# A change to a kernel

A Trainium2 kernel in Tile. Each change is traced through the code before it is run; then its result is given, and at the end why.

## The inputs

From the reference program:

~~~python
D_MODEL = 1024
BATCH = 1
SEQ = 512
DEPTH = 2
N_MIXERS = 2
EPS = 1e-6
SSM_EXPAND = 2
SSM_D_INNER = SSM_EXPAND * D_MODEL
SSM_HEAD_DIM = 64
SSM_HEADS = SSM_D_INNER // SSM_HEAD_DIM
SSM_GROUPS = 8
SSM_HEADS_PER_GROUP = SSM_HEADS // SSM_GROUPS
SSM_STATE = 128
SSM_CONV = 4
SSM_CHUNK = 128
SSM_BC_DIM = SSM_GROUPS * SSM_STATE
SSM_CONV_DIM = SSM_D_INNER + 2 * SSM_BC_DIM
SSM_IN_DIM = SSM_D_INNER + SSM_CONV_DIM + SSM_HEADS
ATT_HEAD_DIM = 64
ATT_Q_HEADS = D_MODEL // ATT_HEAD_DIM
ATT_KV_HEADS = 4
ATT_GQA = ATT_Q_HEADS // ATT_KV_HEADS
ATT_WIDTH = ATT_Q_HEADS * ATT_HEAD_DIM
ATT_KV_WIDTH = ATT_KV_HEADS * ATT_HEAD_DIM
ATT_IN_DIM = 2 * ATT_WIDTH + 2 * ATT_KV_WIDTH
WINDOW = 128
ATT_BLOCK = 128
ROPE_THETA = 500000.0
ROPE_DIM = ATT_HEAD_DIM // 4
N_SSM_LAYERS = (DEPTH + 1) // 2
N_ATT_LAYERS = DEPTH // 2
CHUNK = 64
D_CONV = D_MODEL // 2
N_CONV_GROUPS = 4
CONV_WIDTH = 31
D_POOL = D_MODEL // 2
POOL_WINDOWS = (2, 4, 8, 16)
HG_HEADS = 8
HG_DV = HG_DK
def setup_inputs(seed=0):
    out = dict(first_inputs(seed))
    for name, value in second_inputs(seed + 1).items():
        if name != "x":
            out[name + "_2"] = value
    return out
def setup_inputs(seed=0):
    import zlib
    import numpy as np
    out = dict(_drawn_inputs(seed))
    spreads = {}
    factors = {'att_sinks': 6.453,
     'cp_dw_b_2': 8.0,
     'cp_ln_g_2': 3.464,
     'cp_ln_b_2': 8.0,
     'cp_pool_scale_2': 2.769,
     'hg_gn_g_2': 3.843}
    for name, (base, spread) in spreads.items():
        noise = np.random.default_rng([zlib.crc32(name.encode()), seed]).standard_normal(out[name].shape)
        drawn = base * np.exp(spread * noise) if base else spread * noise
        out[name] = __import__('jax').numpy.asarray(drawn.astype(out[name].dtype))
    for name, factor in factors.items():
        out[name] = (out[name] * factor).astype(out[name].dtype)
    return out
~~~

## The kernel

This version passes the check below. Parts that the changes do not touch are left out, as marked.

~~~python
from contextlib import ExitStack
import numpy as np
import concourse.bass as bass
import concourse.tile as tile
from concourse import mybir
from concourse.bass_utils import run_bass_kernel_spmd
F32 = mybir.dt.float32
F32R = mybir.dt.float32r
AF = mybir.ActivationFunctionType
ALU = mybir.AluOpType
AX = mybir.AxisListType
PSUM = bass.MemoryType.PSUM
P = 128
T = 512
NK = 8
NEG = -1.0e30
# ... lines 17 to 23 left out
    def tile(self, shape, dtype, tag, name):
        banks = self.share[tag]
        b = banks[self.turn[tag] % len(banks)]
        self.turn[tag] += 1
        return self.pool.tile(shape, dtype, tag=f"bank{b}", name=name)
# ... lines 29 to 34 left out
        self.cx = cx
# ... lines 36 to 49 left out
        self.cx.nc.sync.dma_start(out=t[:, :n], in_=ap)
# ... lines 51 to 85 left out
def mmk(cx, out, w, nk, xs, k0=0, first=True, last=True, m=P, a=0, half=None):
# ... lines 87 to 92 left out
def outer(cx, outs, ws, xs, half=None):
# ... lines 94 to 97 left out
def split_scaled(cx, hi, lo, x, g):
    nc = cx.nc
    nc.scalar.activation(out=hi, in_=x, func=AF.Copy, scale=g)
# ... lines 101 to 115 left out
def xpair(cx, k):
    hi = cx.cp.tile([P, T], F32R, tag=f"xh{k}", name=f"xh{k}")
    lo = cx.cp.tile([P, T], F32R, tag=f"xl{k}", name=f"xl{k}")
    return hi, lo
class Norm:
    def __init__(self, cx, n, dim, add, apart=True, quick=False):
        self.cx, self.n, self.dim, self.eng, self.apart, self.quick = cx, n, dim, add, apart, quick
# ... lines 123 to 128 left out
        cx, nc = self.cx, self.cx.nc
# ... lines 130 to 143 left out
    def columns(self, x, at, c0, n):
        for c in range(c0, c0 + n):
            self.cx.nc.tensor.matmul(
                out=self.ps[:, at + c : at + c + 1], lhsT=x[:, c * P : (c + 1) * P],
                rhs=self.cx.ones[:, 0:1], start=True, stop=True,
            )
    def begin(self, half=None, tag="mm"):
        cx = self.cx
        c0, n = (0, 4) if half is None else (2 * half, 2)
        self.ps = cx.ps.tile([P, T], F32, tag=tag, name="ss")
# ... lines 154 to 159 left out
        cx, nc = self.cx, self.cx.nc
# ... lines 161 to 168 left out
    def spread(self, half=None, tag="mm"):
        cx = self.cx
        c0, n = (0, 4) if half is None else (2 * half, 2)
        ps2 = cx.ps.tile([P, T], F32, tag=tag, name="rsb")
        for c in range(n):
            cx.nc.tensor.matmul(
                out=ps2[:, c * P : (c + 1) * P], lhsT=self.r[:, c0 + c : c0 + c + 1].to_broadcast([P, P]),
                rhs=cx.ident, start=True, stop=True,
# ... lines 177 to 182 left out
class Normed:
    def __init__(self, cx, gain):
        self.cx, self.gain = cx, gain
        self.xs = [xpair(cx, k) for k in range(NK)]
        self.rs = cx.cp.tile([P, T], F32, tag="rs", name="rs")
        self.norm = Norm(cx, NK, 1024, cx.nc.vector, apart=False)
    def split(self, k, t=slice(0, T)):
        hi, lo = self.xs[k]
        split_scaled(self.cx, hi[:, t], lo[:, t], self.cx.X[k][:, t], self.gain(k))
    def split_all(self):
        for k in range(NK):
            self.split(k)
    def squares(self):
        for k in range(NK):
            self.norm.add(self.cx.X[k])
    def factors(self, tag="mm"):
        self.norm.begin(tag=tag)
        self.norm.sums()
        self.rcol = self.norm.r
    def spread(self, tag="mm"):
        self.cx.nc.scalar.copy(self.rs, self.norm.spread(tag=tag))
def mamba(cx):
    nc, sp = cx.nc, cx.sp
    with ExitStack() as es:
        lp, ps = cx.layer(es, "l0", mm=(0, 1, 2), tr=(3, 4), cb=(5,), seg=(6,), yd=(7,))
        nm = Normed(cx, lambda k: cx.v("pre_norm", k))
        xs, rs = nm.xs, nm.rs
        nm.split_all()
        H2 = 64
        (w,) = cx.w.next()
        ww = list(cx.w.next())
        pd = ps.tile([P, T], F32, tag="mm", name="pd")
        px = ps.tile([P, T], F32, tag="mm", name="pu")
        for k in range(NK):
            mmk(cx, pd[:H2], w, 1, xs, k, k == 0, k == NK - 1, m=H2, a=k)
            mmk(cx, px, ww[0], 1, xs, k, k == 0, k == NK - 1, a=k)
        ww = list(cx.w.next())
        nm.squares()
        nm.factors("tr")
        px1 = ps.tile([P, T], F32, tag="cb", name="pu")
        mmk(cx, px1, ww.pop(0), NK, xs)
        nm.spread("tr")
        def small(tag):
            where = {"sa": "z0", "sb": "z0", "sc": "z1", "sd": "z1", "dt": "hs", "acs": "hs"}[tag]
            return lp.tile([H2, T], F32, tag=where, name=tag, bufs=2)
        x_ = small("sa")
        nc.vector.tensor_tensor(out=x_, in0=pd[:H2], in1=rs[:H2], op=ALU.mult)
        nc.vector.tensor_scalar(
            out=x_, in0=x_, scalar1=cx.v("dt_bias", 0, H2), scalar2=None, op0=ALU.add
        )
        ab = small("sb")
        nc.vector.scalar_tensor_tensor(out=ab, in0=x_, scalar=-1.0, in1=x_, op0=ALU.mult, op1=ALU.min)
        e = small("sc")
        nc.scalar.activation(out=e, in_=ab, func=AF.Exp)
        den = small("sd")
        nc.vector.tensor_scalar(out=den, in0=e, scalar1=2.0, scalar2=None, op0=ALU.add)
        nc.vector.reciprocal(out=den, in_=den)
        nc.vector.tensor_tensor(out=e, in0=e, in1=den, op=ALU.mult)
        z2 = small("sb")
        nc.vector.tensor_tensor(out=z2, in0=e, in1=e, op=ALU.mult)
        pl = small("sd")
        nc.vector.tensor_scalar(out=pl, in0=z2, scalar1=1.0 / 15, scalar2=None, op0=ALU.mult)
        for c in (13, 11, 9, 7, 5, 3, 1):
            nc.vector.scalar_tensor_tensor(
                out=pl, in0=pl, scalar=1.0 / c, in1=z2 if c > 1 else e, op0=ALU.add, op1=ALU.mult
            )
        nc.vector.tensor_scalar(out=x_, in0=x_, scalar1=0.0, scalar2=None, op0=ALU.max)
        dt = small("dt")
        nc.vector.scalar_tensor_tensor(out=dt, in0=pl, scalar=2.0, in1=x_, op0=ALU.mult, op1=ALU.add)
        ea = sp.tile([H2, 1], F32, tag="ea", name="ea")
        nc.scalar.activation(out=ea, in_=cx.v("a_log", 0, H2), func=AF.Exp)
        a = small("sc")
        nc.vector.tensor_scalar(
            out=a, in0=dt, scalar1=ea[:, 0:1], scalar2=-1.0, op0=ALU.mult, op1=ALU.mult
        )
        acs = small("acs")
        for c in range(4):
            s = slice(c * P, (c + 1) * P)
            nc.vector.tensor_tensor_scan(
                out=acs[:, s], data0=cx.ones[:H2, :], data1=a[:, s], initial=0.0,
                op0=ALU.mult, op1=ALU.add,
            )
        R = lp.tile([72, T], F32R, tag="R", name="R")
        hi64 = lp.tile([H2, T], F32R, tag="z0", name="hi64", bufs=2)
        nc.scalar.copy(hi64, acs)
        nc.scalar.copy(R[0:32], acs[0:32])
        nc.vector.tensor_tensor(
# ... lines 270 to 275 stand in the diff
            out=N[32:64], in0=hi64[32:64].bitcast(F32), in1=acs[32:64], op=ALU.subtract
        )
        scr = cx.dp.tile([8, 32, P], F32, tag="scr", name="scr")
        for r in range(2):
            nc.sync.dma_start(
                out=scr[4 * r : 4 * r + 4].rearrange("c h s -> h c s"),
                in_=N[32 * r : 32 * r + 32].bitcast(F32).rearrange("h (c s) -> h c s", c=4),
            )
        dteT = small("sc")
        for c in range(3):
            s = slice(c * P, (c + 1) * P)
            nc.scalar.activation(
                out=dteT[:32, s], in_=acs[:32, s], func=AF.Exp, scale=-1.0,
                bias=acs[:32, c * P + P - 1 : c * P + P],
            )
        cdT = sp.tile([32, 2], F32, tag="cdT", name="cdT")
        cdd = sp.tile([32, 2, 32], F32, tag="cdd", name="cdd")
        for i in range(2):
            e0 = (i + 1) * P + P - 1
            nc.scalar.activation(out=cdT[:, i : i + 1], in_=acs[:32, e0 : e0 + 1], func=AF.Exp)
            nc.vector.tensor_scalar(
                out=cdd[:, i, :], in0=cx.ident[:32, :32], scalar1=cdT[:, i : i + 1], scalar2=None, op0=ALU.mult
            )
        tok = lp.tile([P, 288], F32, tag="tok", name="tok")
        dtk = tok[:, 0:128].rearrange("p (c h) -> p c h", c=4)
        dek = tok[:, 128:224].rearrange("p (c h) -> p c h", c=3)
        cdk = tok[:, 224:288].rearrange("p (c h) -> p c h", c=2)
        def token_rows():
            pt = ps.tile([P, T], F32, tag="tr", name="pt")
            for c in range(4):
                nc.tensor.transpose(pt[:, 32 * c : 32 * c + 32], dt[:32, c * P : (c + 1) * P], cx.ident[:32, :32])
            for c in range(3):
                nc.tensor.transpose(
                    pt[:, P + 32 * c : P + 32 * c + 32], dteT[:32, c * P : (c + 1) * P], cx.ident[:32, :32]
                )
            nc.tensor.matmul(out=pt[:, 224:288], lhsT=cx.ones[:32, :], rhs=cdd, start=True, stop=True)
            nc.scalar.copy(tok, pt[:, :288])
        cw = lp.tile([P, 160], F32, tag="cw", name="cw")
        at = cx.at["conv_w"]
        nc.vector.tensor_scalar(out=cw, in0=cx.vt[:, at : at + 160], scalar1=0.5, scalar2=None, op0=ALU.mult)
        Y = [None] * 16
        ny = Norm(cx, 16, 2048, nc.gpsimd)
        G = [dict() for _ in range(8)]
        def conv(g, which, w, vt):
            if w is None:
                pu = (px, px1)[vt]
            else:
                pu = ps.tile([P, T], F32, tag="mm", name="pu")
                mmk(cx, pu, w, NK, xs)
            u = lp.tile([P, T], F32, tag="u", name="u", bufs=2)
            nc.vector.tensor_tensor(out=u, in0=pu, in1=rs, op=ALU.mult)
            o = lp.tile([P, T], F32, tag=which, name=which, bufs=2)
            nc.scalar.activation(
                out=o, in_=u, func=AF.Identity, scale=cw[:, 4 * vt + 3 : 4 * vt + 4], bias=cw[:, 128 + vt : 129 + vt]
            )
            for j in (2, 1, 0):
                d = 3 - j
                nc.vector.scalar_tensor_tensor(
                    out=o[:, d:], in0=u[:, : T - d], scalar=cw[:, 4 * vt + j : 4 * vt + j + 1], in1=o[:, d:],
                    op0=ALU.mult, op1=ALU.add,
                )
            silu(cx, nc.vector, o, u)
            G[g][which] = o
        def gate(g, i, w):
            pu = ps.tile([P, T], F32, tag="mm", name="pu")
            mmk(cx, pu, w, NK, xs)
            o = lp.tile([P, T], F32, tag=f"z{i}", name=f"z{i}", bufs=2)
            nc.vector.scalar_tensor_tensor(out=o, in0=pu, scalar=0.5, in1=rs, op0=ALU.mult, op1=ALU.mult)
            u = lp.tile([P, T], F32, tag="u", name="th", bufs=2)
            silu(cx, nc.vector, o, u)
            G[g][f"z{i}"] = o
        def inputs(g, i, w):
            if i < 2:
                conv(g, f"x{i}", w, 2 * g + i)
            elif i == 2:
                conv(g, "B", w, 16 + g)
            elif i == 3:
                conv(g, "C", w, 24 + g)
            else:
                gate(g, i - 4, w)
        def tokens(g, i):
            d = G[g]
            p_ = ps.tile([P, T], F32, tag="tr", name="tr")
            for c in range(4):
                s = slice(c * P, (c + 1) * P)
                nc.tensor.transpose(p_[:, s], d[f"x{i}"][:, s], cx.ident)
            h0 = 4 * g + 2 * i
            if i == 0:
                d["xdt"] = lp.tile([P, 4, 4, 64], F32, tag="xdt", name="xdt", bufs=2)
                d["xde"] = lp.tile([P, 3, 4, 64], F32, tag="xde", name="xde", bufs=1)
            h = slice(2 * i, 2 * i + 2)
            nc.vector.tensor_tensor(
                out=d["xdt"][:, :, h, :],
                in0=p_.rearrange("p (c h q) -> p c h q", c=4, h=2),
                in1=dtk[:, :, h0 : h0 + 2, None].to_broadcast([P, 4, 2, 64]),
                op=ALU.mult,
            )
            nc.gpsimd.tensor_tensor(
                out=d["xde"][:, :, h, :],
                in0=d["xdt"][:, 0:3, h, :],
                in1=dek[:, :, h0 : h0 + 2, None].to_broadcast([P, 3, 2, 64]),
                op=ALU.mult,
            )
        def scores(g):
            d = G[g]
            p_ = ps.tile([P, T], F32, tag="cb", name="cb")
# ... lines 382 to 391 stand in the diff
            for c in range(3):
                s = slice(c * P, (c + 1) * P)
                nc.tensor.transpose(p_[:, s], d["B"][:, s], cx.ident)
            d["bt"] = lp.tile([P, 384], F32, tag="bt", name="bt", bufs=1)
            nc.scalar.copy(d["bt"], p_[:, :384])
        def states(g):
            d = G[g]
            hs = lp.tile([P, 3, 256], F32, tag="hs", name="hs", bufs=2)
            d["hs"] = hs
            for c in range(3):
                p_ = ps.tile([P, T], F32, tag="tr", name="st")
                nc.tensor.matmul(
                    out=p_[:, :256], lhsT=d["bt"][:, c * P : (c + 1) * P], rhs=d["xde"][:, c],
                    start=True, stop=True,
                )
                if c == 0:
                    nc.scalar.copy(hs[:, 0], p_[:, :256])
                else:
                    nc.gpsimd.tensor_tensor(
                        out=hs[:, c].rearrange("p (h q) -> p h q", h=4),
                        in0=hs[:, c - 1].rearrange("p (h q) -> p h q", h=4),
                        in1=cdk[:, c - 1, 4 * g : 4 * g + 4, None].to_broadcast([P, 4, 64]),
                        op=ALU.mult,
                    )
                    nc.vector.tensor_tensor(out=hs[:, c], in0=hs[:, c], in1=p_[:, :256], op=ALU.add)
# ... lines 417 to 448 stand in the diff
            for c in range(3):
                s = slice(c * P, (c + 1) * P)
                nc.tensor.matmul(
                    out=po[:, s], lhsT=d["hs"][:, c, 64 * h0 : 64 * h0 + 128],
                    rhs=d["C"][:, (c + 1) * P : (c + 2) * P], start=True, stop=True,
                )
            nc.vector.tensor_tensor(out=eb, in0=eb, in1=po[:, :384], op=ALU.mult)
            y = lp.tile([P, T], F32, tag="y", name=f"y{t}", bufs=17)
            nc.vector.scalar_tensor_tensor(
                out=y, in0=d[f"x{i}"], scalar=cx.v("ssm_d", t), in1=d["yd"], op0=ALU.mult, op1=ALU.add
            )
            nc.gpsimd.tensor_tensor(out=y[:, P:], in0=y[:, P:], in1=eb, op=ALU.add)
            nc.vector.tensor_tensor(out=y, in0=y, in1=d[f"z{i}"], op=ALU.mult)
            ny.add(y)
            Y[t] = y
        ys = []
        def gained(n):
            for t in range(len(ys), n):
                tag = ("xh" if t < 8 else "xl") + str(t % 8)
                hi = cx.cp.tile([P, T], F32R, tag=tag, name=f"yh{t}")
                lo = lp.tile([P, T], F32R, tag="y", name=f"yl{t}", bufs=17)
                split_scaled(cx, hi, lo, Y[t], cx.v("gate_norm", t))
                ys.append((hi, lo))
        out = []
        def early(i):
            if i % 2 == 0:
                w = cx.w.next()
                p_ = ps.tile([P, T], F32, tag="mm", name="po")
                out.append((p_, w))
                mmk(cx, p_, w[0], 8, ys, 0, True, False)
            else:
                p_, w = out[-1]
                mmk(cx, p_, w[1], 6, ys, 8, False, False)
        for g in range(9):
            for i in range(6):
                if g == 0 and i < 2:
                    inputs(0, i, None)
                elif g < 8:
                    if not ww:
                        ww = list(cx.w.next())
                    inputs(g, i, ww.pop(0))
                elif i < 4:
                    if i == 0:
                        gained(14)
                    early(i)
                if g > 0:
                    q = g - 1
                    if i == 0:
                        if q == 0:
                            token_rows()
                        scores(q)
                        tokens(q, 0)
                    elif i == 1:
                        tokens(q, 1)
                        btok(q)
                        decays(q, 0)
# ... lines 505 to 520 stand in the diff
            mmk(cx, p_, w[1], 2, ys, 14, False, True, a=6)
        rsy = lp.tile([P, T], F32, tag="z0", name="rsy", bufs=2)
        nc.scalar.copy(rsy, ny.finish(tag="tr"))
        held = {}
        def product(m, half=None):
            if m < 2:
                return out[m][0]
            if m not in held:
                held[m] = cx.w.next()
            n = T if half is None else T // 2
            p_ = ps.tile([P, n], F32, tag="mm", name="po")
            for i, w in enumerate(held[m]):
                mmk(cx, p_, w, 8, ys, 8 * i, i == 0, i == 1, half=half)
            return p_
        return post_norm(cx, lp, 0, product, rsy, ["x0", "x0", "x1", "x1", "B", "B", "C", "C"], {}, ("cb", "tr"))
def post_norm(cx, lp, layer, product, rsy, tags, bufs, psum, whole=6):
    nc = cx.nc
    norm = Norm(cx, NK, 1024, nc.vector, quick=True)
    out = [
        lp.tile([P, T], F32, tag=tags[m], name=f"o{m}", bufs=bufs.get(tags[m], 2)) for m in range(NK)
    ]
    def take(m, half=None):
        p_ = product(m, half)
        t = slice(0, T) if half is None else slice(256 * half, 256 * half + 256)
        if rsy is not None:
            nc.vector.tensor_tensor(out=out[m][:, t], in0=p_, in1=rsy[:, t], op=ALU.mult)
        else:
            nc.vector.tensor_copy(out[m][:, t], p_)
        norm.add(out[m][:, t] if rsy is not None or m == NK - 1 else p_, t, m == NK - 1)
    for m in range(whole):
        take(m)
    name, col = (("pre_norm", 8), ("norm_mix", 0))[layer]
    nm = Normed(cx, lambda k: cx.v(name, col + k))
    def update(half, r):
        t = slice(256 * half, 256 * half + 256)
        for m in range(NK):
            o, x = out[m][:, t], cx.X[m][:, t]
            nc.vector.scalar_tensor_tensor(
                out=o, in0=o, scalar=cx.v("post_norm", 8 * layer + m), in1=r[:, :256], op0=ALU.mult, op1=ALU.mult
            )
            nc.vector.tensor_tensor(out=x, in0=x, in1=o, op=ALU.add)
            if m % 2:
                hi, lo = (y[:, t] for y in nm.xs[m])
                nc.scalar.activation(out=hi, in_=x, func=AF.Copy, scale=nm.gain(m))
                nc.scalar.activation(out=o, in_=x, func=AF.Copy, scale=nm.gain(m))
                nc.gpsimd.tensor_tensor(out=lo, in0=o, in1=hi.bitcast(F32), op=ALU.subtract)
            else:
                nm.split(m, t)
    rr = []
    for half in range(2):
        for m in range(whole, NK):
            take(m, half)
        norm.begin(half, tag=psum[0])
        norm.sums(half)
        rr.append(norm.spread(half, tag=psum[1]))
    for half in range(2):
        update(half, rr[half])
    return nm
def rope_tables(cx, lp, pi):
    nc = cx.nc
    TWO_PI_INV = 0.15915494309189535
    MAGIC = 12582912.0
    C1, C2, C3 = 6.28125, 1.93500518798828125e-3, 3.01992452e-7
    cosT = lp.tile([P, T], F32, tag="cosT", name="cosT")
    sinT = lp.tile([P, T], F32, tag="sinT", name="sinT")
    ang = lp.tile([P, T], F32, tag="qr", name="ang", bufs=2)
    nc.vector.tensor_copy(ang, pi)
    nc.vector.tensor_scalar(out=ang, in0=ang, scalar1=cx.v("inv", 0), scalar2=None, op0=ALU.mult)
    k = cosT
    nc.vector.tensor_scalar(out=k, in0=ang, scalar1=TWO_PI_INV, scalar2=MAGIC, op0=ALU.mult, op1=ALU.add)
    nc.vector.tensor_scalar(out=k, in0=k, scalar1=MAGIC, scalar2=None, op0=ALU.subtract)
    for c in (C1, C2, C3):
        nc.vector.scalar_tensor_tensor(out=ang, in0=k, scalar=-c, in1=ang, op0=ALU.mult, op1=ALU.add)
    nc.vector.tensor_scalar(
        out=ang, in0=ang, scalar1=3.1415925, scalar2=-3.1415925, op0=ALU.min, op1=ALU.max
    )
    nc.scalar.activation(out=sinT, in_=ang, func=AF.Sin)
    nc.vector.tensor_scalar(out=sinT, in0=sinT, scalar1=cx.v("sgn", 0), scalar2=None, op0=ALU.mult)
    nc.scalar.activation(out=cosT, in_=ang, func=AF.Sin, scale=0.5)
    nc.vector.tensor_tensor(out=cosT, in0=cosT, in1=cosT, op=ALU.mult)
    nc.vector.tensor_scalar(out=cosT, in0=cosT, scalar1=-2.0, scalar2=1.0, op0=ALU.mult, op1=ALU.add)
    return cosT, sinT
def attention(cx, nm):
    nc, sp = cx.nc, cx.sp
    with ExitStack() as es:
        lp, ps = cx.layer(es, "l1", mm=(6, 7, 1), po=(2,), tr=(3, 4), sc=(0, 5))
        cx.amask = lp.tile([P, 2, 256], F32, tag="amask", name="amask")
        pi = lp.tile([P, T], mybir.dt.int32, tag="qr", name="pi", bufs=2)
        nc.gpsimd.dma_start(out=pi, in_=cx.I["positions"].to_broadcast([P, T]))
        nc.gpsimd.dma_start(out=cx.amask, in_=cx.I["amask"])
# ... lines 611 to 613 left out
        first.append(ps.tile([P, T], F32, tag="po", name="pq"))
# ... lines 615 to 622 left out
        def value(half):
            pv = ps.tile([P, T], F32, tag="sc", name="pv")
            for b in range(2):
# ... lines 626 to 634 left out
                nc.scalar.activation(
                    out=V[:, c], in_=pv[:, 256 * b : 256 * b + 256], func=AF.Copy, scale=rcol[:, c : c + 1]
# ... lines 637 to 654 left out
        for j in range(2):
            kr = rope(first[j])
            for r in (0, 64):
# ... lines 658 to 660 left out
                nc.vector.tensor_scalar(
                    out=kh[:, :P], in0=cx.ident, scalar1=0.0, scalar2=None, op0=ALU.mult
# ... lines 663 to 696 left out
        def score(t, n):
# ... lines 698 to 703 left out
            for i in range(2):
# ... lines 705 to 709 left out
                nc.vector.tensor_tensor_reduce(
                    out=pt[:, i], in0=p_[:, i], in1=cx.amask[:, 0 if n == 0 else 1], scale=0.125,
# ... lines 712 to 715 left out
        def softmax(t):
# ... lines 717 to 720 left out
            for n in range(4):
                for i in range(2):
                    c = 2 * n + i
                    nc.scalar.activation(
                        out=d["p"][n][:, i], in_=d["p"][n][:, i], func=AF.Exp, bias=nm[:, c : c + 1],
# ... lines 726 to 729 left out
            nc.vector.tensor_tensor(
                out=es_.rearrange("p (n i) -> p n i", i=2), in0=nm.rearrange("p (n i) -> p n i", i=2),
                in1=sk[:, None, :].to_broadcast([P, 4, 2]), op=ALU.add,
            )
            nc.scalar.activation(out=es_, in_=es_, func=AF.Exp)
# ... lines 735 to 737 left out
        def values(t):
            d = D[t]
            po = ps.tile([P, T], F32, tag="po", name="po")
            for n in range(4):
# ... lines 742 to 750 left out
                for i in range(2):
                    for b in range(b0, 2):
                        nc.tensor.transpose(tr[:, b, i], pt[:, i, b * P : (b + 1) * P], cx.ident)
# ... lines 754 to 794 left out
def residual(cx, m, p_, t=slice(0, T)):
    x = cx.X[m][:, t]
    cx.nc.vector.tensor_tensor(out=x, in0=p_, in1=x, op=ALU.add)
def ffn(cx, layer, banks, out=None):
    nc = cx.nc
    with ExitStack() as es:
        lp, ps = cx.layer(es, f"ffn{layer}", mm=banks)
# ... lines 802 to 846 left out
def conv_pool(cx, nm):
    nc, sp = cx.nc, cx.sp
    with ExitStack() as es:
        lp, ps = cx.layer(es, "l2", mm=(2, 0, 5, 7, 1), conv=(3, 4), ln=(6,))
# ... lines 851 to 873 left out
        def conv(i):
# ... lines 875 to 877 left out
            for j in range(TAPS_POOL):
                tap = cx.v("dw_w", 31 * i + j)
                t = g if j == 0 else lp.tile([P, T], F32, tag="ct", name="ct", bufs=8)
                if j < TAPS_ACT:
                    nc.scalar.activation(out=t, in_=av[:, j : j + T], func=AF.Copy, scale=tap)
                else:
                    nc.gpsimd.tensor_tensor(out=t, in0=av[:, j : j + T], in1=tap.to_broadcast([P, T]), op=ALU.mult)
# ... lines 885 to 899 left out
        def conv_pe(i):
            d = D[i]
            pc = ps.tile([P, T], F32, tag="conv", name="pc")
            for j in range(31 - TAPS_PE, 31):
# ... lines 904 to 906 left out
                nc.scalar.activation(out=dh, in_=cx.ident, func=AF.Copy, scale=th[:, c])
                nc.scalar.activation(out=dl, in_=cx.ident, func=AF.Copy, scale=tl[:, c])
# ... lines 909 to 991 left out
        for i in range(4):
            nc.tensor.matmul(out=pm, lhsT=cx.ones, rhs=A[i], start=i == 0, stop=i == 3)
# ... lines 994 to 1013 left out
def hgrn(cx):
    nc, sp = cx.nc, cx.sp
    U8 = mybir.dt.uint8
    with ExitStack() as es:
        lp, ps = cx.layer(es, "l3", mm=(0, 1, 2), G=(3, 4), tr=(5, 6), po=(7,))
# ... lines 1019 to 1034 left out
        nc.gpsimd.dma_start(out=lv, in_=cx.I["lvl"])
        nc.vector.tensor_copy(
            msk.rearrange("p l (c t) -> p l c t", c=4), lv[:, :, None, :].to_broadcast([P, 8, 4, 64])
        )
        onesr = lp.tile([P, P], F32R, tag="onesr", name="onesr")
        nc.vector.tensor_copy(onesr, cx.ones)
# ... lines 1041 to 1053 left out
        nc.scalar.activation(out=e0, in_=e0, func=AF.Exp)
        nc.scalar.activation(out=lb, in_=lb, func=AF.Exp)
# ... lines 1056 to 1110 left out
        def value(j, ww):
            V = lp.tile([P, 4, 256], F32, tag="V", name="V", bufs=2)
            for half in range(2):
                pv = ps.tile([P, T], F32, tag="mm", name="pv")
                for i in range(2):
# ... lines 1116 to 1124 left out
                    nc.scalar.activation(
                        out=V[:, c], in_=pv[:, 256 * i : 256 * i + 256], func=AF.Copy, scale=rcol[:, c : c + 1]
# ... lines 1127 to 1129 left out
        def grow(h, i):
# ... lines 1131 to 1144 left out
            by = bass.AP(b.tensor, b.offset, [b.ap[0], [1, 2], [2, n], [0, hs]])
            nc.vector.tensor_tensor(out=ap(new, hs, T - hs), in0=ap(z, hs, T - hs), in1=by, op=ALU.mult)
# ... lines 1147 to 1154 left out
        def even(h):
# ... lines 1156 to 1163 left out
            nc.tensor.matmul(out=p_.rearrange("p c t -> p (c t)"), lhsT=cx.ones, rhs=qk, start=True, stop=True)
# ... lines 1165 to 1190 left out
        def states(h):
# ... lines 1192 to 1195 left out
            for c in range(3):
                s = slice(c * P, (c + 1) * P)
                nc.tensor.transpose(p_[:, s], z[:, 1, s], cx.ident)
# ... lines 1199 to 1212 left out
        def output(h):
# ... lines 1214 to 1232 left out
            nc.scalar.activation(out=sq, in_=p2, func=AF.Ln, scale=1.0 / P, bias=cx.eps[:, 0:1])
            nc.scalar.activation(out=sq, in_=sq, func=AF.Exp, scale=-0.5)
# ... lines 1235 to 1267 left out
            drain(4)
            value(j, cx.w.next())
            for h in (2 * j, 2 * j + 1):
                work.append(lambda h=h: states(h))
                work.append(lambda h=h: output(h))
            drain(7)
        for j in range(4):
            ww = cx.w.next() if j > 1 else (None, None)
            for i in range(2):
                forget(2 * j + i, ww[i])
        gates(0)
        gates(1)
        for h in range(4):
            silu(h)
        with log_set():
            heads(0)
            heads(1)
            drain(2)
            gates(2)
            drain(2)
        for h in (4, 5):
            silu(h)
        with log_set():
            heads(2)
            heads(3)
            drain(2)
            gates(3)
        for h in (6, 7):
            silu(h)
        with log_set():
            drain(len(work))
        ww = []
        for m in range(NK):
            if m % 2 == 0:
                ww = cx.w.next()
            p_ = ps.tile([P, T], F32, tag="G" if m in (3, 4) else "mm", name="po")
            mmk(cx, p_, ww[m % 2], NK, OS)
            residual(cx, m, p_)
def final_norm(cx, down, out):
    nc = cx.nc
    norm = Norm(cx, NK, 1024, nc.vector, quick=True)
    for k in range(NK - 1):
        norm.add(cx.X[k])
    w = [cx.w.next(), cx.w.next()]
    for k in range(NK - 1):
        nc.scalar.activation(out=cx.X[k], in_=cx.X[k], func=AF.Copy, scale=cx.v("final", k))
    r = cx.cp.tile([P, T], F32, tag="rs", name="rn")
    last = cx.X[NK - 1]
    for half in range(2):
        t = slice(256 * half, 256 * half + 256)
        norm.begin(half)
        residual(cx, NK - 1, down(w, half), t)
        y = cx.wp.tile([P, NK, 256], F32, tag="raw", name="y", bufs=2)
        norm.add(last[:, t], t, True)
        norm.sums(half)
        nc.scalar.activation(out=last[:, t], in_=last[:, t], func=AF.Copy, scale=cx.v("final", NK - 1))
        r_ = norm.spread(half)
        nc.scalar.copy(r[:, t], r_[:, :256])
        for k in range(NK):
            pool = k in (0, 2, 4)
            eng = nc.gpsimd if pool else nc.vector
            eng.tensor_tensor(out=y[:, k], in0=cx.X[k][:, t], in1=r[:, t] if pool else r_[:, :256], op=ALU.mult)
        n = (8, 2)[half]
        for k in range(0, NK, n):
            nc.sync.dma_start(
                out=out[k : k + n, :, t].rearrange("k p t -> p k t"), in_=y[:, k : k + n]
            )
class Vectors:
    def __init__(self):
        self.at, self.cols, self.n = {}, [], 0
    def add(self, name, a):
        self.at[name] = self.n
        self.cols.append(a)
        self.n += a.shape[1]
def columns(v):
    return np.ascontiguousarray(v).reshape(-1, P).T
def tiles_k(w):
    k, m = w.shape
    return w.reshape(k // P, P, m // P, P).transpose(2, 1, 0, 3).reshape(m // P, P, k)
def constants():
# ... lines 1348 to 1362 stand in the diff
    amask = np.where(np.stack([first, band], axis=1), f(0), f(NEG)).astype(f)
    lvl = np.zeros((P, 8, 64), f)
    same = lambda n: i[:, None] // n == i[None] // n
    lvl[:, 0] = same(1)[:, 0::2]
    lvl[:, 1] = same(2)[:, 1::2]
    for n in range(1, 7):
        late = i >> n & 1 == 1
        lvl[:, n + 1] = (same(2 << n) & ~late[:, None])[:, late]
# ... lines 1371 to 1379 stand in the diff
def pack(inp):
    a = {k: np.asarray(v) for k, v in inp.items()}
    d = dict(constants())
    vec = Vectors()
    d["xT"] = a["x"][0].T.reshape(NK, P, T)
    vec.add("pre_norm", columns(a["pre_norm"]))
    vec.add("post_norm", columns(a["post_norm"]))
    w = a["ssm_w_in"][0]
    zz, xx, bb, cc, dd = np.split(w, [2048, 4096, 5120, 6144], axis=1)
    order = []
    for g in range(8):
        s2, s1 = slice(256 * g, 256 * g + 256), slice(P * g, P * g + P)
        order += [xx[:, s2], bb[:, s1], cc[:, s1], zz[:, s2]]
    d["w0dt"] = np.concatenate([dd, dd], axis=1).reshape(NK, P, 64).transpose(1, 0, 2).reshape(P, T)
    d["w0in"] = pairs(tiles_k(np.concatenate(order, axis=1)))
    d["w0out"] = tiles_k(a["ssm_w_out"][0])
    cw = a["ssm_conv_w"][0].reshape(4, 32, P)
    vec.add("conv_w", cw.transpose(2, 1, 0).reshape(P, P))
    vec.add("conv_b", columns(a["ssm_conv_b"][0]))
    rows = lambda v: np.concatenate([v, v, v, v]).reshape(P, 1)
    vec.add("dt_bias", rows(a["ssm_dt_bias"][0]))
    vec.add("a_log", rows(a["ssm_a_log"][0]))
    vec.add("ssm_d", np.repeat(a["ssm_d"][0], 64).reshape(16, P).T)
    vec.add("gate_norm", columns(a["ssm_gate_norm"][0]))
    w = a["att_w_in"][0]
    qq, kk, vv, gg = np.split(w, [1024, 1280, 1536], axis=1)
    heads = [(t + 4 * (t // 4), t + 4 * (t // 4) + 4) for t in range(8)]
    perm = np.concatenate([np.arange(64 * h, 64 * h + 64) for p in heads for h in p])
    qt, gt = tiles_k(qq[:, perm]), tiles_k(gg[:, perm])
    qg = [qt[0], gt[0], qt[1]]
    for t in range(1, 8):
        qg += [qt[t + 1], gt[t]] if t < 7 else [gt[7]]
    qg = np.stack(qg)
    d["w1kv"] = np.stack(
        [pairs(tiles_k(kk))[0], vv.reshape(NK, P, 256).transpose(1, 0, 2).reshape(P, 2048)]
    )
    d["w1qg"] = pairs(qg)
    d["w1out"] = pairs(tiles_k(a["att_w_out"][0][perm]))
    d["positions"] = a["positions"]
    vec.add("sinks", np.broadcast_to(a["att_sinks"][0][[h for p in heads for h in p]], (P, 16)))
    inv = np.zeros((P, 1), np.float32)
    sgn = np.zeros((P, 1), np.float32)
    for r in range(P):
        if r % 64 < 16:
            inv[r] = 500000.0 ** (-(r % 8) / 8.0)
            sgn[r] = -1 if r % 64 < 8 else 1
    vec.add("inv", inv)
    vec.add("sgn", sgn)
    vec.add("norm_mix", columns(a["norm_mix_g_2"]))
    vec.add("norm_ffn", columns(a["norm_ffn_g_2"]))
    vec.add("final", columns(a["final_g_2"]))
    w = tiles_k(a["cp_w_in_2"][0])
    d["w2in"] = pairs(np.concatenate([np.stack([w[0:4], w[4:8]], axis=1).reshape(8, P, 1024), w[8:12]]))
    d["w2pool"] = a["cp_pool_w_2"][0].transpose(1, 0, 2).reshape(P, T)
    w = a["cp_w_out_2"][0]
    quads = lambda t: t.reshape(2, 4, P, T).transpose(0, 2, 1, 3).reshape(2, P, 2048)
    d["w2out"] = np.concatenate([quads(tiles_k(w[512:])), quads(tiles_k(w[:512]))])
    vec.add("dw_w", a["cp_dw_w_2"][0].reshape(31, 4, P).transpose(2, 1, 0).reshape(P, 124))
    for n in ("dw_b", "ln_g", "ln_b", "pool_scale"):
        vec.add(n, columns(a[f"cp_{n}_2"][0]))
    cnt = np.ones((P, 4, 16), np.float32)
    for g in range(4):
        n = 2 << g
        cnt[:, g, :n] = n / np.arange(1.0, n + 1)
    vec.add("cnt", cnt.reshape(P, 64))
    w = a["hg_w_in_2"][0]
    qq, ff, vv, gg = np.split(w, 4, axis=1)
    qq, ff, gg = (pairs(tiles_k(x)) for x in (qq, ff, gg))
    vv = vv.reshape(NK, P, 4, 256).transpose(2, 1, 0, 3).reshape(4, P, 2048)
    d["w3in"] = np.stack(
        [*ff, gg[0], gg[1], qq[0], vv[0], qq[1], vv[1], gg[2], qq[2], vv[2], qq[3], vv[3], gg[3]]
    )
    d["w3out"] = pairs(tiles_k(a["hg_w_out_2"][0]))
    vec.add("lb", columns(a["hg_lb_logits_2"]))
    vec.add("gn_g", columns(a["hg_gn_g_2"][0]))
    for i in range(2):
        d[f"wf{i}"] = np.stack([tiles_k(a["ffn_w3_2"][i]), tiles_k(a["ffn_w1_2"][i])], axis=2).reshape(22, P, 2048)
        w = tiles_k(a["ffn_w2_2"][i])
        d[f"wg{i}"] = w.reshape(8, P, 2, 1408).transpose(0, 2, 1, 3).reshape(16, P, 1408)
    d["vec"] = np.concatenate(vec.cols, axis=1)
    d = {k: np.ascontiguousarray(v) for k, v in d.items()}
    return d, vec
def build(tc, I, O, vec, layers=(0, 1, 2, 3)):
    cx = Ctx()
    cx.tc, cx.nc, cx.I = tc, tc.nc, I
    nc = tc.nc
    with ExitStack() as es:
        pool = lambda **k: es.enter_context(tc.tile_pool(**k))
        cx.cp = pool(name="cp", bufs=1)
        cx.wp = pool(name="wp", bufs=1)
        cx.tp = pool(name="tp", bufs=2)
        cx.sp = pool(name="sp", bufs=2)
        cx.ps = Banks(pool(name="ps", bufs=1, space=PSUM))
        cx.dp = pool(name="dp", bufs=1, space=bass.MemoryType.DRAM)
        cp = cx.cp
        cx.mhalf = cp.tile([P, 4], F32, tag="mhalf", name="mhalf")
        nc.vector.memset(cx.mhalf, -0.5)
        cx.first = cp.tile([P, 4], F32, tag="first", name="first")
        nc.scalar.square(cx.first, cx.mhalf)
# ... lines 1479 to 1487 stand in the diff
        cx.vt, cx.at = vt, vec.at
        cx.w = Weights(cx)
        if 0 in layers:
            cx.w.add(I["w0dt"], 512)
            for i in range(2):
                cx.w.add(I["w0in"][0][:, 1024 * i : 1024 * i + 1024], 1024)
            for i in range(1, 24):
                cx.w.add(I["w0in"][i], 2048, i in (2, 3))
            for i in range(8):
                cx.w.add(I["w0out"][i], 2048)
        if 1 in layers:
            for i, ap in enumerate((I["w1kv"][0], I["w1qg"][0], I["w1kv"][1], *(I["w1qg"][i] for i in range(1, 8)))):
                cx.w.add(ap, 2048, i in (0, 2))
            for i in range(4):
                cx.w.add(I["w1out"][i], 2048, i < 2)
        def add_ffn(l):
            for i in range(22):
                cx.w.add(I[f"wf{l}"][i], 2048)
            for i in range(16):
                cx.w.add(I[f"wg{l}"][i], 1408)
        if 2 in layers:
            for i in range(6):
                cx.w.add(I["w2in"][i], 2048, i == 1)
            cx.w.add(I["w2pool"], 512)
            for i in range(4):
                cx.w.add(I["w2out"][i], 2048, i == 1)
            add_ffn(0)
        if 3 in layers:
            for i in range(16):
                cx.w.add(I["w3in"][i], 2048)
            for i in range(4):
                cx.w.add(I["w3out"][i], 2048)
            add_ffn(1)
        cx.X = []
        for k in range(NK):
            t = cp.tile([P, T], F32, tag=f"x{k}", name=f"x{k}")
            if k == 0:
                cx.w._dma()
            nc.sync.dma_start(out=t, in_=I["xT"][k])
            cx.X.append(t)
            if k == 1:
# ... lines 1529 to 1536 stand in the diff
            return n
        nm = None
        if 0 in layers:
            nm = mamba(cx)
        if 1 in layers:
            nm = attention(cx, nm or entry("pre_norm", 8))
        if 2 in layers:
            conv_pool(cx, nm or entry("norm_mix", 0))
            ffn(cx, 0, (3, 4, 6, 2, 0, 5, 7, 1))
        if 3 in layers:
            hgrn(cx)
            ffn(cx, 1, (3, 4, 5, 6, 7, 0, 1, 2), O["out"])
        else:
            for k in range(NK):
                nc.sync.dma_start(out=O["out"][k], in_=cx.X[k])
def kernel(**inputs):
    import concourse.bacc as bacc
    arrays, vec = pack(inputs)
    nc = bacc.Bacc("TRN2", target_bir_lowering=False, num_devices=1)
    ins = {
        k: nc.dram_tensor(k, v.shape, mybir.dt.from_np(v.dtype), kind="ExternalInput").ap()
        for k, v in arrays.items()
    }
    outs = {"out": nc.dram_tensor("out", (NK, P, T), F32, kind="ExternalOutput").ap()}
    with tile.TileContext(nc) as tc:
        build(tc, ins, outs, vec)
    r = run_bass_kernel_spmd(nc, [arrays], core_ids=[0])
    return np.ascontiguousarray(r.results[0]["out"].reshape(NK * P, T).T)[None]
~~~

## The check

Each version is built for the chip and then run in the instruction-level simulator with its race detector on. The run must end, and the outputs must be finite and agree with the reference within bounds. A version can fail by a data race, a semaphore race, a deadlock, NaN or inf, wrong values, a read of memory that it has not written, or a refusal by the build. The simulator fills memory that was never written with NaN and refuses most reads of bytes that still belong to an earlier tile. Tile gives a tile its slot at its first write; tiles of one tag take their slots in the order in which the code first writes them, while other ready work may be reordered; a deadlock over slots is found when the kernel is built. The race detector takes semaphore waits and drains, with what follows from them, as order. Queue order serves between TensorE's matmuls and transposes, except in the row-tile case below; on another engine it does not order a compute instruction's write after an earlier compute instruction's read, whatever the distance. It also counts as data races, when nothing orders them, two engines on one PSUM bank and 32-partition quadrant, reads included; two matmuls from different row tiles of one tiling mode into one bank and quadrant; and two Pool instructions in which different Q7 cores both read or both write the same 16 partitions, the cores being counted from each operand's start partition. A wait on an engine's compute instruction covers its earlier compute instructions. Most reads of SBUF or PSUM bytes last written under another tensor's name are refused, padding included.

## Change 1, to the kernel above

~~~diff
--- before.py
+++ after.py
@@ -270,6 +270,8 @@
             out=R[32:64], in0=acs[32:64], in1=hi64[32:64].bitcast(F32), op=ALU.subtract
         )
         nc.gpsimd.dma_start(out=R[64:72], in_=cx.I["selc"])
+        selp = lp.tile([72, 32], F32, tag="selp", name="selp")
+        nc.gpsimd.dma_start(out=selp, in_=cx.I["selp"])
         N = lp.tile([H2, T], F32R, tag="z0", name="N", bufs=2)
         nc.scalar.activation(out=N[0:32], in_=acs[0:32], func=AF.Copy, scale=-1.0)
         nc.vector.tensor_tensor(
@@ -382,10 +384,18 @@
             for c in range(4):
                 s = slice(c * P, (c + 1) * P)
                 nc.tensor.matmul(out=p_[:, s], lhsT=d["B"][:, s], rhs=d["C"][:, s], start=True, stop=True)
+            by = lambda t: t.rearrange("p (c l) -> p c l", c=4)
+            nc.vector.tensor_tensor(
+                out=by(p_), in0=by(p_), in1=cx.keep[:, None, :].to_broadcast([P, 4, P]), op=ALU.mult
+            )
             d["cb"] = p_
             d["lt"] = lp.tile([72, 6, P], F32R, tag="lt", name="lt", bufs=2)
-            nc.gpsimd.dma_start(out=d["lt"][0:64], in_=cx.I["selh"][:, g])
+            nc.gpsimd.dma_start(out=d["lt"][0:64, 0:4], in_=cx.I["selh"][:, g])
             nc.gpsimd.dma_start(out=d["lt"][64:72, 0:4], in_=scr[:, 4 * g : 4 * g + 4])
+            nc.gpsimd.tensor_copy(
+                d["lt"][:, 4:6].rearrange("r i (h q) -> r (i h) q", h=2),
+                selp[:, 4 * g : 4 * g + 4, None].to_broadcast([72, 4, 64]),
+            )
         def btok(g):
             d = G[g]
             p_ = ps.tile([P, T], F32, tag="tr", name="tr")
@@ -417,32 +427,28 @@
         def decays(g, h):
             d = G[g]
             p_ = ps.tile([P, T], F32, tag="seg", name="seg")
-            nc.tensor.matmul(out=p_, lhsT=d["lt"][:, h], rhs=R, start=True, stop=False)
-            nc.tensor.matmul(
-                out=p_, lhsT=cx.identr, rhs=cx.negm[:, None, :].to_broadcast([P, 4, P]), start=False, stop=True
-            )
+            nc.tensor.matmul(out=p_, lhsT=d["lt"][:, h], rhs=R, start=True, stop=True)
             m = lp.tile([P, T], F32, tag="dec", name="dec", bufs=3)
             nc.scalar.activation(out=m, in_=p_, func=AF.Exp)
-            nc.vector.tensor_tensor(out=m, in0=m, in1=d["cb"], op=ALU.mult)
+            nc.vector.scalar_tensor_tensor(out=m, in0=m, scalar=1.0, in1=d["cb"], op0=ALU.min, op1=ALU.mult)
             d[h] = m
-        def diagonal(g, h):
+        def diagonal(g, i):
             d = G[g]
-            if h % 2 == 0:
-                d["yd"] = ps.tile([P, T], F32, tag="yd", name="yd")
-            r0 = 64 * (h % 2)
+            d["yd"] = ps.tile([P, T], F32, tag="yd", name="yd")
             for c in range(4):
                 s = slice(c * P, (c + 1) * P)
-                nc.tensor.matmul(
-                    out=d["yd"][r0 : r0 + 64, s], lhsT=d["xdt"][:, c, h], rhs=d[h][:, s], start=True, stop=True
-                )
+                for r in range(2):
+                    h = 2 * i + r
+                    nc.tensor.matmul(
+                        out=d["yd"][64 * r : 64 * r + 64, s], lhsT=d["xdt"][:, c, h], rhs=d[h][:, s],
+                        start=True, stop=True,
+                    )
         def finish(g, i):
             d = G[g]
             t = 2 * g + i
             pe = ps.tile([P, T], F32, tag="tr", name="eb")
             h0 = 2 * i
-            nc.tensor.matmul(
-                out=pe, lhsT=d["lt"][0:64, 4 + i], rhs=R[0:64], start=True, stop=True
-            )
+            nc.tensor.matmul(out=pe, lhsT=d["lt"][:, 4 + i], rhs=R, start=True, stop=True)
             eb = lp.tile([P, 384], F32, tag="eb", name="eb", bufs=1)
             nc.scalar.activation(out=eb, in_=pe[:, P:], func=AF.Exp)
             po = ps.tile([P, T], F32, tag="tr", name="yo")
@@ -505,16 +511,14 @@
                     elif i == 2:
                         decays(q, 1)
                         states(q)
-                        diagonal(q, 0)
                     elif i == 3:
                         decays(q, 2)
-                        diagonal(q, 1)
+                        diagonal(q, 0)
                         finish(q, 0)
                     elif i == 4:
                         decays(q, 3)
-                        diagonal(q, 2)
                     else:
-                        diagonal(q, 3)
+                        diagonal(q, 1)
                         finish(q, 1)
         gained(16)
         for p_, w in out:
@@ -1348,15 +1352,16 @@
     f = np.float32
     ident = np.eye(P, dtype=f)
     i = np.arange(P)
-    negm = np.where(i[:, None] > i[None, :], f(NEG), f(0)).astype(f)
+    keep = np.where(i[:, None] > i[None, :], f(0), f(1)).astype(f)
     selc = np.zeros((8, 4, P), f)
     for c in range(4):
         selc[c, c] = selc[4 + c, c] = 1
-    selh = np.zeros((64, 8, 6, P), f)
+    selh = np.zeros((64, 8, 4, P), f)
+    selp = np.zeros((72, 32), f)
     for h in range(32):
         for r in (h, 32 + h):
             selh[r, h // 4, h % 4] = 1
-            selh[r, h // 4, 4 + h % 4 // 2, 64 * (h % 2) : 64 * (h % 2) + 64] = 1
+            selp[r, h] = 1
     j = np.arange(256)
     band = (j[None] > i[:, None]) & (j[None] <= i[:, None] + P)
     first = band & (j[None] >= P)
@@ -1371,9 +1376,10 @@
     return {
         "amask": amask,
         "lvl": lvl,
-        "cst": np.concatenate([ident, np.ones((P, P), f), negm], axis=1),
+        "cst": np.concatenate([ident, np.ones((P, P), f), keep], axis=1),
         "selc": selc.reshape(8, T),
         "selh": selh,
+        "selp": selp,
     }
 def pairs(t):
     return t.reshape(t.shape[0] // 2, 2, P, t.shape[2]).transpose(0, 2, 1, 3).reshape(t.shape[0] // 2, P, -1)
@@ -1479,9 +1485,7 @@
         vt = cp.tile([P, vec.n], F32, tag="vec", name="vec")
         nc.scalar.dma_start(out=vt, in_=I["vec"])
         cst = cp.tile([P, 384], F32, tag="cst", name="cst")
-        cx.ident, cx.ones = cst[:, 0:P], cst[:, P : 2 * P]
-        cr = cp.tile([P, 256], F32R, tag="cr", name="cr")
-        cx.identr, cx.negm = cr[:, :P], cr[:, P:]
+        cx.ident, cx.ones, cx.keep = cst[:, 0:P], cst[:, P : 2 * P], cst[:, 2 * P :]
         cx.eps = cp.tile([P, 1], F32, tag="eps", name="eps")
         nc.vector.memset(cx.eps, 1e-6)
         cx.v = lambda name, k, rows=P: vt[:rows, vec.at[name] + k : vec.at[name] + k + 1]
@@ -1529,8 +1533,6 @@
                 cx.w._dma()
             if k == 2:
                 nc.sync.dma_start(out=cst, in_=I["cst"])
-                nc.vector.tensor_copy(cr[:, :P], cst[:, 0:P])
-                nc.vector.tensor_copy(cr[:, P:], cst[:, 256:384])
         def entry(name, col):
             n = Normed(cx, lambda k: cx.v(name, col + k))
             n.split_all()
~~~

### Trace

1. Hunks in diff order.
- mamba: `selp`, F32 [72, 32], own tag in `lp`, loaded by a Pool-queue DMA from `I["selp"]`.
- `scores`: a vector multiply in place on the `cb` PSUM tile (bank 5) by `cx.keep`. The `selh` load shrinks to `lt[0:64, 0:4]`, and a Pool copy fills `lt[:, 4:6]`.
- `decays`: the mask matmul goes, and the exp output is capped at 1 while multiplying by `cb`.
- `diagonal(g, i)`: one call now makes both 64-row halves of `yd` (bank 7).
- `finish`: the contraction grows from 64 to 72 rows.
- Schedule: diagonals run at i == 3 and i == 5.
- Constants: `keep` replaces `negm`, `selh` is [64, 8, 4, P], and `selp` is new.
- build: `cr`, `identr` and `negm` and their two copies go.

2. Does `selp` match its source in shape and content? Host `selp = np.zeros((72, 32), f)`, with `selp[r, h] = 1` for r = h and 32+h. Rows 64 to 71 stay zero. The DMA destination is the whole [72, 32] tile, so every byte the Pool copy reads has been loaded. `constants()` returns the array, `d = dict(constants())` carries it, and `kernel` declares it from `arrays`. Source and destination are both float32. It closes.

3. Index check of the copy. `lt[:, 4:6]` is [72, 2, 128]; `"r i (h q) -> r (i h) q"` with h=2 gives [72, 4, 64]. Strides are i = 128 and h = 64, so (i h) merges with step 64. The source `selp[:, 4g : 4g+4, None]` broadcasts to the same shape.
- g=0: blocks carry heads 0, 1, 2, 3. The old rule put head h at `4 + h%4//2`, offset `64*(h%2)`: head 0 at slot 4 offset 0, head 1 at slot 4 offset 64, head 2 at slot 5 offset 0. These are equal.
- g=3: columns 12 to 15, so head 14 lands at slot 5 offset 0.
- g=7: columns 28 to 31, the last in range.

4. Who writes all of `lt` before its readers? Rows 0-63 slots 0-3 come from `selh[:, g]`, now [64, 4, P]. Rows 64-71 slots 0-3 come from `scr`. All 72 rows of slots 4-5 come from the Pool copy. `finish` now reads `lt[:, 4 + i]` with `R`, 72 rows. Rows 64-71 of R come from `dma_start(out=R[64:72], in_=cx.I["selc"])`, finite 0 and 1, against zeros, so they add zero. The former gap in slots 4-5 rows 64-71 is filled.

5. Is the Pool copy legal and ordered? Both operands are in SBUF and start at partition 0, so the same cores serve the same partitions. It writes bytes disjoint from both DMAs into the tile. Its 0/1 values survive F32R conversion exactly. Tile tracks the copy against the `selp` DMA and the later matmuls and supplies the waits. Slot reuse with bufs=2: g=2 takes the g=0 slot, whose last reader `finish(0, 1)` is written before `scores(1)`. No cycle arises.

6. The in-place multiply on `cb`. Output and in0 are the PSUM tile in fp32, and in1 is `keep` in SBUF, so just one tensor input comes from PSUM, which is what the Trainium skill's PSUM page allows. Four matmuls write bank 5, then VectorE reads and writes it. Could VectorE meet TensorE in the bank? That page wants ordering by bank and quadrant between engines; these are accesses of one tile, and Tile generates that wait. `decays` reads on VectorE after the multiply, also as a tracked dependency. The next PE write of bank 5 is `scores(q+1)`, after `decays(q, 3)` in code.

7. Mask orientation. `keep` is 0 where i[:, None] > i[None], partition s above column l, the same condition that held `NEG` before. `scores` gives partition s from B and column l from C. Chunks c = 0..3 each get the same [P, P] mask by broadcast. The `cst` column range 256:384 equals `cst[:, 2 * P :]`.

8. What does exp see without the mask? For l ≥ s, acs[l] - acs[s] ≤ 0 because `a` is negative, so exp is at most about 1 and `min` with 1.0 changes only rounding. For l < s the exponent is positive and grows with the summed decay: at s=127, l=0 it is the total of 127 steps. Above roughly 88, fp32 exp yields inf. Then `min(inf, 1.0)` = 1 and 1 times the masked cb 0 is 0. So no NaN forms and the output stays finite. An intermediate inf in `m` remains possible, depending on `ssm_a_log` and `ssm_dt_bias`, whose draw is left out. The check asks for finite outputs; whether an intermediate inf alone is refused cannot be settled from the printed lines.

9. Can `p_` itself be non-finite? acs values are finite and the selectors are 0/1, so a single K=72 matmul with `start=True, stop=True` overwrites the bank cleanly. Dropping the second matmul leaves no open group.

10. `diagonal`: i=0 uses h = 0, 1 and i=1 uses h = 2, 3, with `xdt[:, c, h]` [128, 64]. Outputs are partitions 0-63 and 64-127 of bank 7, different column tiles with K=128 from row 0. Does alternating halves clear something? The zero region is the bank times the written quadrants, so r=0 touches quadrants 0-1 and r=1 touches 2-3. Nothing accumulates anyway. The PSUM page permits different column tiles in one bank.

11. Slots of `dec`, bufs=3: i=1, 2, 3 write d0, d1, d2. `diagonal(q, 0)` then reads d0 and d1, before `decays(q, 3)` at i=4 takes d0's slot. At i=5 d2 and d3 are read. Next group d0 takes d1's slot, free by then. `yd`: `finish(q, 0)` consumes the first in `y` before `diagonal(q, 1)` claims the bank. `xdt` is complete after `tokens(q, 1)` at i=1. No deadlock.

12. Removed names: `identr` and `negm` have no remaining use in the printed lines; omitted regions cannot be judged. Space: `cr` frees 1 KiB per partition for the constant pool, while `selp` adds 128 bytes to `lp`.

13. Weighing: indices, slots, banks and coverage all close. The riskiest new access is exp on the unmasked triangle; it closes for the output by `op0=ALU.min` ahead of the multiply by the zeroed `cb`. The remaining doubt is an inf on the way if decay totals pass 88. The forecast is a pass, with E as the alternative.

Verdict before the run: it passes the check (chance of passing: 69 in 100).

### Result

The version produced NaN or inf.

~~~text
NonfiniteError: dt.float32@seg_627_set:[[512, 128], [1, 512]]_acted has 207 nonfinite elements, 0.31585693359375%
~~~

## Trying a fix

Step 8 found this fault. The message names the `seg` tile after its activation: 207 of 128 x 512 elements, 0.316 percent, are nonfinite, so the check does refuse the intermediate inf. The exponent has to be bounded ahead of `AF.Exp`, because `ALU.min` follows too late.

~~~diff
--- before.py
+++ after.py
@@ -430,5 +430,6 @@
             nc.tensor.matmul(out=p_, lhsT=d["lt"][:, h], rhs=R, start=True, stop=True)
             m = lp.tile([P, T], F32, tag="dec", name="dec", bufs=3)
-            nc.scalar.activation(out=m, in_=p_, func=AF.Exp)
+            nc.vector.tensor_scalar(out=m, in0=p_, scalar1=0.0, scalar2=None, op0=ALU.min)
+            nc.scalar.activation(out=m, in_=m, func=AF.Exp)
             nc.vector.scalar_tensor_tensor(out=m, in0=m, scalar=1.0, in1=d["cb"], op0=ALU.min, op1=ALU.mult)
             d[h] = m
~~~

VectorE caps the exponent at 0 while it copies `p_` into `m`, so exp stays near or below 1 and the masked `cb` still zeroes the upper terms. Kept terms have exponents at most about 0 and change only by rounding. No tile or slot is added; `m` gets its first write from VectorE, and Tile orders that against the matmul and the exp. The remaining risk is a later fault that the inf hid, such as in `diagonal` or `finish`. Chance of passing: 88 in 100.

The patched version passed the check.

The passing run confirms that bounding the exponent cures the overflow on these inputs; the patched version was not run on a chip. The patch adds one VectorE pass over the `seg` bank per `decays` call, and keeps the change's removal of the mask matmul. With the exponent at most 0, the old `op0=ALU.min` is left nearly without effect, and the run does not show whether it is still needed.

## Why change 1 failed

The check lists "NaN or inf" as a failure without confining it to the outputs. Before the change, `cx.negm` put about -1e30 on the masked exponents, so exp gave 0 there. Without it those exponents reach `AF.Exp` unbounded, and those past about 88 give inf.

By the code's arithmetic a chip would likely be unharmed: min(inf, 1.0) is 1, and 1 times the zeroed `cb` is 0. The Trainium skill's ScalarE page says that exp overflows far positive. By the same arithmetic the patch leaves the outputs as they were, up to rounding; what it removes is the inf on the way, which the check refuses.

The trace in hindsight. Step 8 found the inf in `m` but then wrote "whether an intermediate inf alone is refused cannot be settled from the printed lines". The check's list of failures names "NaN or inf" separately from its sentence on finite outputs, which already pointed to a refusal. Step 13 then closed the risk "for the output" by the `min`, which runs after the overflow, and its forecast of a pass was false.

The magnitude was left as an open doubt. A mean step of only about 0.7 over 127 steps passes 88, and a step is `dt`, a softplus that is ln 2 at input 0, times `exp(a_log)`. The cap at 1.0 was itself a sign that values above 1 were expected. The exact draw is not printed, yet the risk deserved more weight.

Step 9 is true of `p_`, whose exponents are finite, but it says nothing of their exp. Step 7 on the mask and step 11 on the slots hold. The patched version passed, so no second fault showed.

To carry over. When a mask added before an exp is replaced by a cap or a zero factor after it, see whether the exponent on the masked elements can pass about 88 in fp32. If it can, a zero factor with no cap makes NaN from the inf, while a `min` after the exp keeps the product finite. Under a check that refuses inf on the way, that later `min` does not help, and the exponent has to be bounded before the exp.
